# A change to a kernel

A Trainium2 kernel in Tile. Each change is traced through the code before it is run; then its result is given, and at the end why.

## The inputs

From the reference program:

~~~python
D_MODEL = 2048
BATCH = 1
SEQ = 256
DEPTH = 1
HEAD_DIM = 128
A_HEADS = 4
A_QK_DIM = 64
A_V_DIM = 2 * A_QK_DIM
B_HEADS = 4
C_HEADS = 6
C_PATTERNS = ((128, 1), (512, 4), (2048, 16))
BLOCK = 128
D_FF = 4 * D_MODEL
N_BRANCH = 3
EPS = 1e-6
NEG_INF = -1e30
A_QK_W = A_HEADS * 2 * A_QK_DIM
A_WIDTH = A_HEADS * A_V_DIM
B_WIDTH = B_HEADS * HEAD_DIM
C_WIDTH = C_HEADS * HEAD_DIM
PROJ_SPLITS = (A_QK_W, A_QK_W, A_WIDTH,
               B_WIDTH, B_WIDTH, B_WIDTH, B_HEADS,
               C_WIDTH, C_WIDTH, C_WIDTH,
               N_BRANCH * D_MODEL)
IN_COLS = sum(PROJ_SPLITS)
kernel_name = "hybrid_diff_fox_dilated_gated_block"
_drawn_inputs = setup_inputs
def setup_inputs(seed: int = 0) -> dict:
    key = jax.random.key(seed)
    ks = jax.random.split(key, 24)
    def nrm(k, shape, scale):
        return jax.random.normal(k, shape, jnp.float32) * scale
    def gain(k, shape):
        return 1.0 + 0.02 * jax.random.normal(k, shape, jnp.float32)
    return {
        "x": nrm(ks[0], (BATCH, SEQ, D_MODEL), 1.0),
        "g_mix_norm": gain(ks[1], (DEPTH, D_MODEL)),
        "w_in": nrm(ks[2], (DEPTH, D_MODEL, IN_COLS), D_MODEL ** -0.5),
        "b_forget": 2.0 + 0.1 * jax.random.normal(ks[3], (DEPTH, B_HEADS), jnp.float32),
        "b_gate": nrm(ks[4], (DEPTH, N_BRANCH * D_MODEL), 0.02),
        "g_q_a": gain(ks[5], (DEPTH, A_QK_DIM)),
        "g_k_a": gain(ks[6], (DEPTH, A_QK_DIM)),
        "lam_q1": nrm(ks[7], (DEPTH, A_QK_DIM), 0.1),
        "lam_k1": nrm(ks[8], (DEPTH, A_QK_DIM), 0.1),
        "lam_q2": nrm(ks[9], (DEPTH, A_QK_DIM), 0.1),
        "lam_k2": nrm(ks[10], (DEPTH, A_QK_DIM), 0.1),
        "g_sub_a": gain(ks[11], (DEPTH, A_V_DIM)),
        "g_q_b": gain(ks[12], (DEPTH, HEAD_DIM)),
        "g_k_b": gain(ks[13], (DEPTH, HEAD_DIM)),
        "g_q_c": gain(ks[14], (DEPTH, HEAD_DIM)),
        "g_k_c": gain(ks[15], (DEPTH, HEAD_DIM)),
        "w_up_a": nrm(ks[16], (DEPTH, A_WIDTH, D_MODEL), A_WIDTH ** -0.5),
        "w_up_b": nrm(ks[17], (DEPTH, B_WIDTH, D_MODEL), B_WIDTH ** -0.5),
        "w_up_c": nrm(ks[18], (DEPTH, C_WIDTH, D_MODEL), C_WIDTH ** -0.5),
        "w_out": nrm(ks[19], (DEPTH, D_MODEL, D_MODEL), D_MODEL ** -0.5),
        "g_ffn_norm": gain(ks[20], (DEPTH, D_MODEL)),
        "w_ff_in": nrm(ks[21], (DEPTH, D_MODEL, D_FF), D_MODEL ** -0.5),
        "w_ff_out": nrm(ks[22], (DEPTH, D_FF, D_MODEL), D_FF ** -0.5),
    }
def setup_inputs(seed=0):
    import zlib
    import numpy as np
    out = dict(_drawn_inputs(seed))
    spreads = {}
    factors = {'g_mix_norm': 3.327,
     'b_forget': 3.795,
     'b_gate': 8.0,
     'g_q_a': 6.769,
     'g_k_a': 6.814,
     'lam_k1': 30.632,
     'lam_q2': 21.847,
     'lam_k2': 32.165,
     'g_sub_a': 19.815,
     'g_q_b': 8.0,
     'g_k_b': 8.0,
     'g_q_c': 8.0,
     'g_k_c': 8.0,
     'g_ffn_norm': 3.374,
     'lam_q1': 8.0}
    for name, (base, spread) in spreads.items():
        noise = np.random.default_rng([zlib.crc32(name.encode()), seed]).standard_normal(out[name].shape)
        drawn = base * np.exp(spread * noise) if base else spread * noise
        out[name] = __import__('jax').numpy.asarray(drawn.astype(out[name].dtype))
    for name, factor in factors.items():
        out[name] = (out[name] * factor).astype(out[name].dtype)
    return out
~~~

## The kernel

This version passes the check below. Parts that the changes do not touch are left out, as marked.

~~~python
import math
from collections import deque
from contextlib import ExitStack
import numpy as np
import concourse.bass as bass
import concourse.tile as tile
from concourse import mybir
from concourse._compat import with_exitstack
F32 = mybir.dt.float32
F32R = mybir.dt.float32r
AF = mybir.ActivationFunctionType
ALU = mybir.AluOpType
AX = mybir.AxisListType
PSUM = bass.MemoryType.PSUM
P = 128
S = 256
DM = 2048
KT = DM // P
DFF = 4 * DM
AH, BH, CH = 4, 4, 6
EPS = 1e-6
NEG = -1e30
LAM_INIT = 0.8 - 0.6 * math.exp(0.0)
# ... lines 24 to 26 left out
PROJ_STRIPS = [
# ... lines 28 to 32 left out
GATE_STRIPS = [[(G0 + b * DM + c * 512, 512)] for c in range(4) for b in range(3)]
COL_STRIPS = [[(c * 512, 512)] for c in range(4)]
GA = 2
SH = 3
K1, K2 = [0, 1, 4], [2, 3, 5]
SUBS = [(0, 2), (2, 1)]
NREST = KT // GA - SH
def _order(*parts):
    return [(p, i) if p != "n" else "n" for p in parts for i in range(len(SUBS) if p != "n" else 1)]
UNIT = _order("B11", "T2", "n", "n", "T3", "n", "T1", "n", "B21", "n", "T4", "n", "B22", "n", "n", "n", "n")
UNIT_LATE = _order("n", "n", "n", "n", "n", "B11", "T2", "T3", "n", "T1", "n", "B21", "n", "T4", "B22", "n", "n")
UNIT_NORMAL = [(kg, c) for kg in range(SH, KT // GA) for c in range(2)]
V_MIX, V_FFN = 0, 16
V_QA, V_KA, V_SUB, V_QB, V_KB, V_QC, V_KC = range(32, 39)
NVEC = 39
def _strip_width(strip):
    return sum(n for _, n in strip)
def _blocked(mat, strips, g):
    k = mat.shape[0]
    out = []
    for strip in strips:
        sub = np.concatenate([mat[:, c:c + n] for c, n in strip], axis=1) if len(strip) > 1 else \
            mat[:, strip[0][0]:strip[0][0] + strip[0][1]]
        n = sub.shape[1]
        out.append(np.ascontiguousarray(sub.reshape(k // (P * g), g, P, n).transpose(0, 2, 1, 3)).reshape(-1))
    return np.concatenate(out)
def _units(mat, orders):
    w = mat.reshape(KT, P, -1, 2, 512)
    out = []
    for u, order in enumerate(orders):
        block = lambda kts, c: out.append(np.ascontiguousarray(w[kts, :, u, c].transpose(1, 0, 2)).reshape(-1))
        rest = iter(UNIT_NORMAL)
        for k in order:
            if k == "n":
                kg, c = next(rest)
                block([GA * kg + g for g in range(GA)], c)
            elif k == ("B11", 0):
                for kts, c in ((K1, 0), (K2, 1), (K1, 1), (K2, 0)):
                    block(kts, c)
    return np.concatenate(out)
@with_exitstack
def tile_block(ctx: ExitStack, tc: tile.TileContext, io):
    nc = tc.nc
    const = ctx.enter_context(tc.tile_pool(name="const", bufs=1))
    wp = ctx.enter_context(tc.tile_pool(name="wp", bufs=4))
    ps_acc = ctx.enter_context(tc.tile_pool(name="ps_acc", bufs=4, space=PSUM))
    ps_tp = ctx.enter_context(tc.tile_pool(name="ps_tp", bufs=2, space=PSUM))
    ps_sc = ctx.enter_context(tc.tile_pool(name="ps_sc", bufs=2, space=PSUM))
    ident = const.tile([P, P], F32, name="ident")
    tri = const.tile([P, 2 * P], F32, name="tri")
    vecs = const.tile([P, NVEC], F32, name="vecs")
    maskb = const.tile([P, 2 * P], F32, name="maskb")
    bf = const.tile([P, BH], F32, name="bf")
    lamv = const.tile([P, 4, 64], F32, name="lamv")
    expo = const.tile([P, 8], F32, name="expo")
    stat = const.tile([P, 2, 4], F32, name="stat")
    rstd = const.tile([P, 2], F32, name="rstd")
    lam = const.tile([P, 1], F32, name="lam")
    gsub = const.tile([P, 1], F32, name="gsub")
    stat2 = const.tile([P, 2, 4], F32, name="stat2")
    nc.scalar.dma_start(vecs, io["vecs"])
    nc.gpsimd.memset(expo, -0.5)
    nc.scalar.copy(stat2.rearrange("p a b -> p (a b)"), expo)
    def vcol(i):
        return vecs[:, i:i + 1]
    posts, attn = deque(), deque()
    def step(queue):
        try:
            next(queue[0][1])
        except StopIteration:
            queue.popleft()
    def pump():
        for queue in (posts, attn):
            if queue:
                step(queue)
    def drain(queue, label):
        while any(l == label for l, _ in queue):
            step(queue)
    plan = deque()
    for strip in PROJ_STRIPS:
        plan.extend([("w_proj", GA, _strip_width(strip))] * (KT // GA))
    plan.extend([("w_gate", GA, 512)] * (4 * KT // GA))
    for c in range(4):
        for name, nk in (("w_up_a", AH), ("w_up_b", BH), ("w_up_c", CH)):
            plan.extend([(name, GA, 512)] * (nk // GA))
        plan.extend([("w_gate", GA, 512)] * (min(3, 8 - 3 * c) * KT // GA))
    plan.extend([("w_out", GA, 512)] * (4 * KT // GA))
    def plan_units(name, orders=(UNIT, UNIT)):
        for order in orders:
            plan.extend((name, GA, 512) if k == "n" else (name, k) for k in order)
    for q in range(4):
        if q == 0:
            plan.extend([("w_ff_in", GA, 512)] * (4 * KT // GA))
            plan_units("w_ff_out", (UNIT_LATE, UNIT))
        else:
            plan_units("w_ff_in")
            plan_units("w_ff_out")
    offs = {}
    last_load = [None]
    pool = [None]
    ahead = deque()
    def wload(name, g, n, pieces=1, between=None):
        off = offs.get(name, 0)
        size = P * g * n
        offs[name] = off + size
        src = io[name][off:off + size].rearrange("(p g n) -> p g n", p=P, g=g)
        raw = wp.tile([P, g, n], F32, tag="raw", name="raw")
        hi = wp.tile([P, g, n], F32R, tag="whi", name="whi")
        lo = wp.tile([P, g, n], F32R, tag="wlo", name="wlo")
        for i in range(pieces):
            gs = slice(i * g // pieces, (i + 1) * g // pieces)
            if between and i:
                between()
            last_load[0] = nc.sync.dma_start(raw[:, gs, :], src[:, gs, :]).ins
        for i in range(pieces):
            gs = slice(i * g // pieces, (i + 1) * g // pieces)
            nc.scalar.copy(hi[:, gs, :], raw[:, gs, :])
            nc.vector.tensor_tensor(lo[:, gs, :], raw[:, gs, :], hi[:, gs, :].bitcast(F32), op=ALU.subtract)
        return hi, lo
    blocks = {}
    def uload(name, which):
        def block():
            off = offs.get(name, 0)
            size = P * SH * 512
            offs[name] = off + size
            raw = pool[0].tile([P, SH, 512], F32, tag="sraw", name="sraw")
            last_load[0] = nc.sync.dma_start(
                raw, io[name][off:off + size].rearrange("(p g n) -> p g n", p=P, g=SH)).ins
            return raw
        b = blocks
        if which == ("B11", 0):
            b.update({k: block() for k in ("B11", "B22", "B12", "B21")})
        elif which == ("T2", 0):
            b["T3"] = b.pop("B12")
            nc.vector.tensor_tensor(b["T3"], b["B22"], b["T3"], op=ALU.subtract)
            b["T2"] = pool[0].tile([P, SH, 512], F32, tag="sraw", name="sraw")
            nc.vector.tensor_tensor(b["T2"], b["B11"], b["T3"], op=ALU.add)
        elif which == ("T1", 0):
            b["T1"] = b.pop("B11")
            nc.vector.tensor_tensor(b["T1"], b["B22"], b["T2"], op=ALU.subtract)
        elif which == ("T4", 0):
            b["T4"] = b.pop("T2")
            nc.vector.tensor_tensor(b["T4"], b["B21"], b["T4"], op=ALU.subtract)
        g0, n = SUBS[which[1]]
        hi = wp.tile([P, n, 512], F32R, tag="whi", name="whi")
        lo = wp.tile([P, n, 512], F32R, tag="wlo", name="wlo")
        split_into(hi, lo, b[which[0]][:, g0:g0 + n])
        return hi, lo
    def load(dst, src):
        with tc.issue_after(last_load[0]):
            nc.sync.dma_start(dst, src)
    def wahead(depth=2, **how):
        while plan and len(ahead) <= depth:
            what = plan.popleft()
            ahead.append((what, wload(*what, **how) if len(what) == 3 else uload(*what)))
    def wnext(*what):
        wahead()
        got, tiles = ahead.popleft()
        assert got == what, (got, what)
        return tiles
    def strip_rows(name, n, nkt, xh, xl, before=None):
        acc = [ps_acc.tile([P, 512], F32, tag="acc", name="acc") for _ in range(2)]
        for kg in range(0, nkt, GA):
            if before:
                before(kg // GA)
            hi, lo = wnext(name, GA, n)
            for t in range(2):
                for xs, ws, first, last in ((xh, hi, True, False), (xl, hi, False, False), (xh, lo, False, True)):
                    for g in range(GA):
                        kt = kg + g
                        nc.tensor.matmul(
                            acc[t][:, :n], lhsT=xs(kt, t), rhs=ws[:, g, :],
                            start=(first and kt == 0), stop=(last and kt == nkt - 1),
                        )
            pump()
        return acc
    def split_into(hi, lo, src, scale=None):
        if scale is None:
            nc.scalar.copy(hi, src)
            nc.vector.tensor_tensor(lo, src, hi.bitcast(F32), op=ALU.subtract)
        else:
            nc.scalar.activation(hi, src, AF.Copy, scale=scale)
            nc.vector.scalar_tensor_tensor(lo, src, scale, hi.bitcast(F32), op0=ALU.mult, op1=ALU.subtract)
    def unit(name, sums, xh, xl, early, late, order=UNIT):
        bank, r = {}, {}
        home = {"B21": (0, 0), "T4": (0, 1), "B22": (1, 0)}
        tiles = deque(UNIT_NORMAL)
        def passes(acc, x, ws, n, first, last):
            for i, (hl, w) in enumerate(((0, ws[0]), (1, ws[0]), (0, ws[1]))):
                for g in range(n):
                    nc.tensor.matmul(acc, lhsT=x(hl, g), rhs=w[:, g, :],
                                     start=(first and i == 0 and g == 0), stop=(last and i == 2 and g == n - 1))
        def rest(c, t):
            fresh = (c, t) not in r
            if fresh:
                r[c, t] = ps_acc.tile([P, 512], F32, tag="acc", name="acc")
            return r[c, t], fresh
        for what in order:
            if what == "n":
                ws = wnext(name, GA, 512)
                kg, c = tiles.popleft()
                for t in range(2):
                    acc, fresh = rest(c, t)
                    passes(acc, lambda hl, g: (xh, xl)[hl](kg * GA + g, t), ws, GA, fresh, kg == KT // GA - 1)
                if kg == KT // GA - 1:
                    for t in range(2):
                        late(c, t, r[c, t])
            else:
                ws = wnext(name, what)
                k, (g0, n) = what[0], SUBS[what[1]]
                if k in home:
                    acc, fresh = rest(*home[k])
                else:
                    fresh = k not in bank
                    if fresh:
                        pool_, tag = (ps_sc, "sc") if len(bank) < 2 else (ps_tp, "tp")
                        bank[k] = pool_.tile([P, 512], F32, tag=tag, name="pp")
                    acc = bank[k]
                end = what[1] == len(SUBS) - 1
                passes(acc, lambda hl, g: sums[k](hl, g0 + g), ws, n, fresh, end and k not in home)
                if k == "T1" and end:
                    early(bank["B11"], bank["T2"], bank["T3"], bank["T1"])
            pump()
    mid = ExitStack()
    act = mid.enter_context(tc.tile_pool(name="act", bufs=1))
    xT = act.tile([P, KT, 2, S], F32R, name="xT")
    oT = act.tile([P, AH + BH + CH, 2, S], F32R, name="oT")
    att = ExitStack()
    ap = att.enter_context(tc.tile_pool(name="att", bufs=2))
    def xload(j, step=2):
        xt = ap.tile([P, 2, S], F32, tag="qk", name="xt", bufs=5)
        for i in range(0, 2, step):
            nc.sync.dma_start(xt[:, i:i + step, :], io["xT"][:, 2 * j + i:2 * j + i + step, :])
            for kt in range(2 * j + i, 2 * j + i + step):
                split_into(xT[:, kt, 0, :], xT[:, kt, 1, :], xt[:, kt - 2 * j, :], vcol(V_MIX + kt))
            if step == 1 and i == 0:
                yield
    def x_stats(i):
        c, t = i // 2, i % 2
        xr = ap.tile([P, 512], F32, tag="z", name="xr", bufs=4)
        load(xr, io["x"][t * P:(t + 1) * P, c * 512:(c + 1) * 512])
        sq = ap.tile([P, 512], F32, tag="sq", name="sq", bufs=1)
        nc.scalar.activation(sq, xr, AF.Square, accum_out=stat[:, t, c:c + 1])
        if i == 7:
            ss = ap.tile([P, 8], F32, tag="ss", name="ss", bufs=4)
            nc.vector.tensor_reduce(ss[:, 0:2], stat, axis=AX.X, op=ALU.add)
            nc.gpsimd.tensor_scalar(ss[:, 0:2], ss[:, 0:2], 1.0 / DM, EPS, op0=ALU.mult, op1=ALU.add)
            nc.gpsimd.tensor_tensor(rstd, ss[:, 0:2], expo[:, 0:2], op=ALU.pow)
    def small_things():
        load(ident, io["consts"][:, 0:P])
        load(tri, io["consts"][:, P:3 * P])
        load(maskb, io["consts"][:, 3 * P:5 * P])
        load(bf, io["b_forget"].to_broadcast([P, BH]))
        load(lamv.rearrange("p a b -> p (a b)"), io["lam"].to_broadcast([P, 256]))
        nc.vector.tensor_scalar(gsub, vcol(V_SUB), 1.0 - LAM_INIT, None, op0=ALU.mult)
        lp = ap.tile([P, 2, 64], F32, tag="lp", name="lp", bufs=1)
        nc.vector.tensor_tensor(lp, lamv[:, 0:2, :], lamv[:, 2:4, :], op=ALU.mult)
        ls = ap.tile([P, 8], F32, tag="ss", name="ls", bufs=4)
        nc.vector.tensor_reduce(ls[:, 0:2], lp, axis=AX.X, op=ALU.add)
        nc.scalar.activation(ls[:, 2:4], ls[:, 0:2], AF.Exp)
        nc.vector.tensor_tensor(lam, ls[:, 2:3], ls[:, 3:4], op=ALU.subtract)
        nc.vector.tensor_scalar(lam, lam, LAM_INIT, None, op0=ALU.add)
    def rows_of(tl):
        return (lambda kt, t: tl[:, kt, 0, t * P:(t + 1) * P]), (lambda kt, t: tl[:, kt, 1, t * P:(t + 1) * P])
    xh, xl = rows_of(xT)
    def pow_rsqrt(dst, src, nh, d):
        nc.gpsimd.tensor_scalar(src, src, 1.0 / d, EPS, op0=ALU.mult, op1=ALU.add)
        nc.gpsimd.tensor_tensor(dst, src, expo[:, :nh], op=ALU.pow)
    def qk_post(zs, d, parts, dst):
        nh = 512 // d
        rns = {}
        def stats(t):
            sq = ap.tile([P, 512], F32, tag="sq", name="sq", bufs=1)
            nc.vector.tensor_tensor(sq, zs[t], zs[t], op=ALU.mult)
            ss = ap.tile([P, 8], F32, tag="ss", name="ss", bufs=4)
            nc.vector.tensor_reduce(ss[:, :nh], sq.rearrange("p (h d) -> p h d", d=d), axis=AX.X, op=ALU.add)
            rns[t] = ap.tile([P, 8], F32, tag="rn", name="rn", bufs=4)
            pow_rsqrt(rns[t][:, :nh], ss[:, :nh], nh, d)
        def norm(t):
            zh = zs[t].rearrange("p (h d) -> p h d", d=d)
            nc.vector.tensor_tensor(zh, zh, rns[t][:, :nh, None].to_broadcast([P, nh, d]), op=ALU.mult)
        def turn(t):
            tp = ps_tp.tile([P, 4, P], F32, tag="tp", name="tp")
            for i in range(4):
                nc.tensor.transpose(tp[:, i, :], zs[t][:, i * P:(i + 1) * P], ident)
            for lo_, hi_, col in parts:
                nc.scalar.activation(dst[:, lo_:hi_, t * P:(t + 1) * P], tp[:, lo_:hi_, :], AF.Copy, scale=vcol(col))
# ... lines 320 to 329 left out
    def evac_rows(acc, n, tag="z", bufs=4):
        zs = []
        for t in range(2):
            z = ap.tile([P, 512], F32, tag=tag, name="zs", bufs=bufs)
            nc.scalar.activation(z[:, :n], acc[t][:, :n], AF.Copy, scale=rstd[:, t:t + 1])
            zs.append(z)
        return zs
    def qk_strip(d, parts, label):
        acc = strip_rows("w_proj", 512, KT, xh, xl)
        drain(posts, label)
        zs = evac_rows(acc, 512)
        dst = ap.tile([P, 4, S], F32, tag="qk", name="qk", bufs=5)
        posts.append((label, qk_post(zs, d, parts, dst)))
        return dst
    def v_strip(n):
        acc = strip_rows("w_proj", n, KT, xh, xl)
        v = ap.tile([P, 2, 512], F32, tag="v", name="v", bufs=3)
        nv = min(n, 512) if n != 260 else 256
        for t in range(2):
            nc.scalar.activation(v[:, t, :nv], acc[t][:, :nv], AF.Copy, scale=rstd[:, t:t + 1])
        return v, acc
    def softmax_unit(scs, bias, scale, nks):
        outs = []
        mx = ap.tile([P, 4], F32, tag="mx", name="mx", bufs=4)
        sm = ap.tile([P, 4], F32, tag="sm", name="sm", bufs=4)
        rc = ap.tile([P, 4], F32, tag="rc", name="rc", bufs=4)
        for j, (sc, b, nk) in enumerate(zip(scs, bias, nks)):
            s = ap.tile([P, 2, S], F32, tag="s", name="s", bufs=4)
# ... lines 358 to 370 left out
    def attend_a(q, k, v):
        tab = ap.tile([P, 6, S], F32, tag="tab", name="tab", bufs=2)
        load(tab[:, 0:AH, :].rearrange("p a b -> p (a b)"),
                            io["consts"][:, 5 * P:5 * P + AH * S])
        osb = [ap.tile([P, AH, P], F32, tag="o", name="o", bufs=2) for _ in range(2)]
        yield
        for hp in range(2):
            for b in range(2):
                nk = P * (b + 1)
                scs = [ps_sc.tile([P, 2, S], F32, tag="sc", name="sc") for _ in range(2)]
# ... lines 381 to 393 left out
                tp = ps_tp.tile([P, 2, 2, P], F32, tag="tp", name="tp")
# ... lines 395 to 397 left out
                pT = ap.tile([P, 2, 2, P], F32, tag="pT", name="pT", bufs=3)
                nc.scalar.copy(pT[:, :, :b + 1, :], tp[:, :, :b + 1, :])
                yield
                po = ps_sc.tile([P, 2, P], F32, tag="sc", name="po")
# ... lines 402 to 408 left out
        for b in range(2):
            sq = ap.tile([P, 512], F32, tag="sq", name="sq", bufs=1)
            of = osb[b].rearrange("p h d -> p (h d)")
            nc.vector.tensor_tensor(sq, of, of, op=ALU.mult)
            ss = ap.tile([P, 8], F32, tag="ss", name="ss", bufs=4)
            nc.vector.tensor_reduce(ss[:, :AH], sq.rearrange("p (h d) -> p h d", d=P), axis=AX.X, op=ALU.add)
            rn = ap.tile([P, 8], F32, tag="rn", name="rn", bufs=4)
# ... lines 416 to 419 left out
            tp = ps_tp.tile([P, AH, P], F32, tag="tp", name="tp")
# ... lines 421 to 425 left out
    def attend_bc(qa, ka, va, bias, heads, base):
        for u in range(heads // 2):
            hs = (2 * u, 2 * u + 1)
            s0 = ps_sc.tile([P, 2, S], F32, tag="sc", name="sc")
            s1 = ps_sc.tile([P, 2, S], F32, tag="sc", name="sc")
# ... lines 431 to 440 left out
            for i in range(2):
                tp = ps_tp.tile([P, 4, P], F32, tag="tp", name="tp")
# ... lines 443 to 445 left out
                pT = ap.tile([P, 4, P], F32, tag="pT", name="pT", bufs=3)
# ... lines 447 to 449 left out
            po = ps_sc.tile([P, 2, S], F32, tag="sc", name="po")
# ... lines 451 to 456 left out
    def attend_c(q0, qk1, k2, v0, v1):
        tab = ap.tile([P, 6, S], F32, tag="tab", name="tab", bufs=2)
        c0 = 5 * P + AH * S
        load(tab.rearrange("p a b -> p (a b)"), io["consts"][:, c0:c0 + CH * S])
        yield
        yield from attend_bc(
            lambda h: q0[:, h, :] if h < 4 else qk1[:, h - 4, :],
            lambda h: qk1[:, 2 + h, :] if h < 2 else k2[:, h - 2, :],
            lambda h, t: (v0 if h < 4 else v1)[:, t, (h % 4) * P:(h % 4 + 1) * P],
            lambda h: (tab[:, h:h + 2, P:], tab[:, h:h + 2, :]),
            CH, AH + BH,
        )
    nf = const.tile([P, 2, BH], F32, name="nf")
    nq = const.tile([P, 2, BH], F32, name="nq")
    ss2 = const.tile([P, 2], F32, name="ss2")
    const.tile([P, 104], F32, name="fill")
    def forget(zf):
        w = [ap.tile([P, 2, BH], F32, tag=f"fw{i}", name="fw", bufs=1) for i in range(5)]
# ... lines 475 to 491 left out
        pn = ps_sc.tile([P, 2, BH], F32, tag="sc", name="pn")
# ... lines 493 to 498 left out
    def attend_b(q, k, v):
        t1 = ap.tile([P, 6, S], F32, tag="tab", name="tab", bufs=2)
        t0 = ap.tile([P, BH, P], F32, tag="tab0", name="tab0", bufs=1)
        for hp in range(2):
            nfb = ap.tile([P, 2, 2, P], F32, tag="sq", name="nfb", bufs=1)
            nc.vector.tensor_copy(nfb, nf[:, :, 2 * hp:2 * hp + 2, None].to_broadcast([P, 2, 2, P]))
            yield
            pn = ps_sc.tile([P, 2, S], F32, tag="sc", name="pn")
# ... lines 507 to 520 left out
    first = xload(0, step=1)
    wahead(depth=0, pieces=2, between=lambda: next(first))
    for _ in first:
        pass
    for j in (1, 2):
        for _ in xload(j):
# ... lines 527 to 531 left out
    q0 = ap.tile([P, 4, S], F32, tag="qk", name="qk", bufs=5)
    posts.append(("c", qk_post(evac_rows(acc0, 512), P, [(0, 4, V_QC)], q0)))
    qk1 = ap.tile([P, 4, S], F32, tag="qk", name="qk", bufs=5)
    posts.append(("c", qk_post(evac_rows(acc1, 512), P, [(0, 2, V_QC), (2, 4, V_KC)], qk1)))
    k2 = qk_strip(P, [(0, 4, V_KC)], "c")
    v0, _ = v_strip(512)
    v1, acc = v_strip(260)
    zf = ap.tile([P, 2, BH], F32, tag="zf", name="zf", bufs=1)
# ... lines 540 to 546 left out
    vb, _ = v_strip(512)
# ... lines 548 to 551 left out
    va, _ = v_strip(512)
# ... lines 553 to 555 left out
    def gate_strips(n):
        for _ in range(n):
            c, b = todo.popleft()
            bias = act.tile([P, 512], F32, tag="bg", name="bgt", bufs=2)
            col = b * DM + c * 512
            load(bias, io["b_gate"][:, col:col + 512].to_broadcast([P, 512]))
            acc = strip_rows("w_gate", 512, KT, xh, xl)
            for t in range(2):
                g = act.tile([P, 512], F32, tag="gate", name="gate", bufs=8)
                nc.vector.scalar_tensor_tensor(g, acc[t], rstd[:, t:t + 1], bias, op0=ALU.mult, op1=ALU.add)
                gates[c, b, t] = g
# ... lines 567 to 571 left out
    right = out_side.enter_context(tc.tile_pool(name="right", bufs=1, side="right"))
    mT = right.tile([P, KT, 2, S], F32R, name="mT")
    right.tile([P, 120], F32, name="fill_r")
    up = ExitStack()
    upp = up.enter_context(tc.tile_pool(name="upp", bufs=2))
    up_parts = (("w_up_a", AH, 0), ("w_up_b", BH, AH), ("w_up_c", CH, AH + BH))
    def up_chunk(c):
        m = [upp.tile([P, 512], F32, tag="m", name="m", bufs=4) for _ in range(2)]
# ... lines 580 to 590 left out
        for t in range(2):
            tp = ps_tp.tile([P, 4, P], F32, tag="tp", name="tp")
            for i in range(4):
                nc.tensor.transpose(tp[:, i, :], m[t][:, i * P:(i + 1) * P], ident)
            cs = slice(t * P, (t + 1) * P)
            split_into(mT[:, 4 * c:4 * c + 4, 0, cs], mT[:, 4 * c:4 * c + 4, 1, cs], tp)
    for c in range(4):
        up_chunk(c)
        gate_strips(min(3, len(todo)))
    up.close()
    mid.close()
    ff = ctx.enter_context(tc.tile_pool(name="ff", bufs=1))
    x1 = ff.tile([P, 2, DM], F32, name="x1")
    x1T = ff.tile([P, KT, 2, S], F32R, name="x1T")
    load(x1, io["x"].rearrange("(t p) d -> p t d", p=P))
    mh, ml = rows_of(mT)
    for c in range(4):
        acc = strip_rows("w_out", 512, KT, mh, ml)
        cs = slice(c * 512, (c + 1) * 512)
        for t in range(2):
            nc.vector.tensor_tensor(x1[:, t, cs], acc[t], x1[:, t, cs], op=ALU.add)
            sq = ff.tile([P, 512], F32, tag="y", name="sq2", bufs=4)
            nc.scalar.activation(sq, x1[:, t, cs], AF.Square, accum_out=stat2[:, t, c:c + 1])
        for j in range(2):
            tp = ps_tp.tile([P, 2, S], F32, tag="tp", name="tp")
            for i in range(2):
                kt = 4 * c + 2 * j + i
                for t in range(2):
                    nc.tensor.transpose(tp[:, i, t * P:(t + 1) * P], x1[:, t, kt * P:(kt + 1) * P], ident)
            for i in range(2):
                kt = 4 * c + 2 * j + i
                split_into(x1T[:, kt, 0, :], x1T[:, kt, 1, :], tp[:, i, :], vcol(V_FFN + kt))
    nc.vector.tensor_reduce(ss2, stat2, axis=AX.X, op=ALU.add)
    nc.gpsimd.tensor_scalar(ss2, ss2, 1.0 / DM, EPS, op0=ALU.mult, op1=ALU.add)
    nc.gpsimd.tensor_tensor(ss2, ss2, expo[:, 0:2], op=ALU.pow)
    out_side.close()
    wfill = ctx.enter_context(tc.tile_pool(name="wfill", bufs=1, side="right"))
    wfill.tile([P, 120], F32, name="fill_w")
    wff = ctx.enter_context(tc.tile_pool(name="wff", bufs=6, side="right"))
    pool[0] = wff
    x1h, x1l = rows_of(x1T)
    S_USE = {"T1": 0, "T2": 1, "T3": 2, "B22": 3}
    def sums_of(a, ss):
        (a11, a12), (a21, a22) = a
        n = ss.shape[3]
        sf = ff.tile([P, 4, n, P], F32, tag="sf", name="sf", bufs=1)
        a21s = ff.tile([P, n, P], F32, tag="a21", name="a21s", bufs=1)
        nc.scalar.copy(a21s, a21)
        nc.vector.tensor_tensor(sf[:, 0], a22, a21s, op=ALU.add)
        nc.vector.tensor_tensor(sf[:, 2], a11, a21s, op=ALU.subtract)
        nc.vector.scalar_tensor_tensor(sf[:, 1], a11, -1.0, sf[:, 0], op0=ALU.mult, op1=ALU.add)
        nc.vector.tensor_tensor(sf[:, 3], a12, sf[:, 1], op=ALU.subtract)
        split_into(ss[:, 0], ss[:, 1], sf)
    def sums_for(at, ss):
        sums = {k: (lambda hl, g, i=i: ss[:, hl, i, g, :]) for k, i in S_USE.items()}
        sums["B11"] = lambda hl, g: at(K1[g], hl, slice(0, P))
        sums["B21"] = lambda hl, g: at(K2[g], hl, slice(0, P))
        sums["T4"] = lambda hl, g: at(K2[g], hl, slice(P, S))
        return sums
    def partial_sums(p1, p6, p7, p5):
        p1s = ff.tile([P, 512], F32, tag="p1", name="p1s", bufs=1)
        uu = ff.tile([P, 2, 512], F32, tag="uu", name="uu", bufs=1)
        wz = ff.tile([P, 2, 512], F32, tag="wz", name="wz", bufs=1)
        nc.scalar.copy(p1s, p1)
        nc.vector.tensor_tensor(uu[:, 0, :], p6, p1s, op=ALU.add)
        nc.vector.tensor_tensor(uu[:, 1, :], p7, uu[:, 0, :], op=ALU.add)
        nc.vector.tensor_tensor(wz, p5[:, None, :].to_broadcast([P, 2, 512]), uu, op=ALU.add)
        return p1s, uu[:, 1, :], wz
    def hidden_rows(ys, hh, ss, wait):
        for _ in range(wait):
            yield
        tps = []
        for t in range(2):
            yield
            tp = ps_tp.tile([P, 4, P], F32, tag="tp", name="tp")
            for i in range(4):
                nc.tensor.transpose(tp[:, i, :], ys[t][:, i * P:(i + 1) * P], ident)
            ts = slice(t * P, (t + 1) * P)
            split_into(hh[:, :, 0, ts], hh[:, :, 1, ts], tp)
            tps.append(tp)
        if ss is not None:
            yield
            g0, n = SUBS[ss[1]]
            sums_of([[tp[:, n * i:n * i + n, :] for i in range(2)] for tp in tps], ss[0][:, :, :, g0:g0 + n, :])
    rrow = ff.tile([P, S], F32, name="rrow")
    sx = ff.tile([P, 2, 4, SH, P], F32R, name="sx")
    scaled = []
    def scale_rows():
        tp = ps_sc.tile([P, S], F32, tag="sc", name="rr")
        for t in range(2):
            dg = ff.tile([P, P], F32, tag="a21", name="dg", bufs=1)
# ... lines 682 to 684 left out
        for g in range(0, KT, 4):
            yield
            f = wff.tile([P, 4, S], F32, tag="sraw", name="xs")
# ... lines 688 to 690 left out
            nc.vector.tensor_tensor(f, f, rrow[:, None, :].to_broadcast([P, 4, S]), op=ALU.mult)
            scaled.append(f)
    def split_rows():
        yield
        for g, f in enumerate(scaled):
            yield
            split_into(x1T[:, 4 * g:4 * g + 4, 0, :], x1T[:, 4 * g:4 * g + 4, 1, :], f)
            if g < len(SUBS):
                yield
                g0, n = SUBS[g]
                sums_of([[f[:, n * j:n * j + n, i * P:(i + 1) * P] for j in range(2)] for i in range(2)],
                        sx[:, :, :, g0:g0 + n, :])
    for q in range(4):
        hid = [ff.tile([P, 4, 2, S], F32R, tag="hid", name="hid", bufs=4) for _ in range(4)]
        ss = ff.tile([P, 2, 4, SH, P], F32R, tag="ss", name="ss", bufs=1)
        for sidx in range(4 if q == 0 else 0):
            if sidx == 1:
                attn.append(("x", scale_rows()))
            acc = strip_rows("w_ff_in", 512, KT, x1h, x1l)
            ys = []
            for t in range(2):
                y = ff.tile([P, 512], F32, tag="y", name="y", bufs=4)
                nc.scalar.activation(y, acc[t], AF.Relu, scale=ss2[:, t:t + 1])
                nc.scalar.activation(y, y, AF.Square)
                ys.append(y)
            posts.append(("h", hidden_rows(ys, hid[sidx], (ss, sidx) if sidx < len(SUBS) else None, 1)))
        for u in range(2 if q else 0):
            more = {}
            def early(*p):
                more[0, 0], more[0, 1], wz = partial_sums(*p)
                more[1, 0], more[1, 1] = wz[:, 0, :], wz[:, 1, :]
            def late(c, t, acc):
                y = ff.tile([P, 512], F32, tag="y", name="y", bufs=4)
                nc.vector.tensor_tensor(y, acc, more[c, t], op=ALU.add)
                nc.scalar.activation(y, y, AF.Relu)
                nc.scalar.activation(y, y, AF.Square)
                more["y", t] = y
                if t:
                    i = 2 * u + c
                    posts.append(("h", hidden_rows([more["y", 0], y], hid[i], (ss, i) if i < len(SUBS) else None,
                                                   0 if c else 2)))
            unit("w_ff_in", sums_for(lambda kt, hl, ts: x1T[:, kt, hl, ts], sx), x1h, x1l, early, late)
        if q == 0:
            drain(attn, "x")
            attn.append(("x", split_rows()))
        hidh = lambda kt, t: hid[kt // 4][:, kt % 4, 0, t * P:(t + 1) * P]
        hidl = lambda kt, t: hid[kt // 4][:, kt % 4, 1, t * P:(t + 1) * P]
        for u in range(2):
            cols = [slice(1024 * u + 512 * c, 1024 * u + 512 * (c + 1)) for c in range(2)]
            def early(*p):
                p1s, u3, wz = partial_sums(*p)
                nc.vector.tensor_tensor(x1[:, 0, cols[0]], p1s, x1[:, 0, cols[0]], op=ALU.add)
                nc.vector.tensor_tensor(x1[:, 1, cols[0]], u3, x1[:, 1, cols[0]], op=ALU.add)
                nc.vector.tensor_tensor(x1[:, :, cols[1]], wz, x1[:, :, cols[1]], op=ALU.add)
            def late(c, t, acc):
                nc.vector.tensor_tensor(x1[:, t, cols[c]], acc, x1[:, t, cols[c]], op=ALU.add)
                if q == 3:
                    load(io["out"][t * P:(t + 1) * P, cols[c]], x1[:, t, cols[c]])
            unit("w_ff_out", sums_for(lambda kt, hl, ts: hid[kt // 4][:, kt % 4, hl, ts], ss), hidh, hidl, early, late,
                 UNIT_LATE if (q, u) == (0, 0) else UNIT)
        drain(attn, "x")
def _consts():
    f = np.float32
    i = np.arange(P)[:, None]
    dist = (P + i - np.arange(2 * P)[None, :])
    causal = np.where(dist >= 0, f(0), f(NEG)).astype(f)
    cols = [np.eye(P, dtype=f)]
    cols.append((np.arange(P)[:, None] <= np.arange(P)[None, :]).astype(f))
    cols.append(np.ones((P, P), f))
    cols.append(causal)
    def slopes(n):
        return [f(2.0) ** (f(-8.0) * f(h) / f(n)) for h in range(1, n + 1)]
    for sl in slopes(AH):
        cols.append(np.where(dist >= 0, -sl * dist.astype(f), f(NEG)).astype(f))
    count = ((dist >= 0) & (dist <= 128)).astype(int) + ((dist >= 0) & (dist % 4 == 0)) + \
        ((dist >= 0) & (dist % 16 == 0))
    logs = np.where(count > 0, np.log(np.maximum(count, 1)), 0.0)
    for sl in slopes(CH):
        cols.append(np.where(count > 0, (-sl * dist.astype(f)).astype(np.float64) + logs, NEG).astype(f))
    return np.ascontiguousarray(np.concatenate(cols, axis=1))
def kernel(**inputs):
    import concourse.bacc as _bacc
    from concourse.bass_utils import run_bass_kernel_spmd as _run
    a = {k: np.asarray(v) for k, v in inputs.items()}
    x = a["x"][0]
    w_in = a["w_in"][0]
    rows = lambda v: v[0].reshape(KT, P).T
    two = lambda v: np.concatenate([v[0], v[0]])[:, None]
    one = lambda v: v[0][:, None]
    arrays = {
        "x": np.ascontiguousarray(x),
        "xT": np.ascontiguousarray(x.T.reshape(KT, P, S).transpose(1, 0, 2)),
        "vecs": np.ascontiguousarray(np.concatenate(
            [rows(a["g_mix_norm"]), rows(a["g_ffn_norm"]), two(a["g_q_a"]), two(a["g_k_a"]), one(a["g_sub_a"]),
             one(a["g_q_b"]), one(a["g_k_b"]), one(a["g_q_c"]), one(a["g_k_c"])], axis=1)),
        "lam": np.concatenate([a["lam_q1"], a["lam_q2"], a["lam_k1"], a["lam_k2"]], axis=1),
        "b_forget": np.ascontiguousarray(a["b_forget"]),
        "b_gate": np.ascontiguousarray(a["b_gate"]),
        "consts": _consts(),
        "w_proj": _blocked(w_in, PROJ_STRIPS, GA),
        "w_gate": _blocked(w_in, GATE_STRIPS, GA),
        "w_up_a": _blocked(a["w_up_a"][0], COL_STRIPS, GA),
        "w_up_b": _blocked(a["w_up_b"][0], COL_STRIPS, GA),
        "w_up_c": _blocked(a["w_up_c"][0], COL_STRIPS, GA),
        "w_out": _blocked(a["w_out"][0], COL_STRIPS, GA),
        "w_ff_in": np.concatenate(
            [_blocked(a["w_ff_in"][0][:, :DM], COL_STRIPS, GA), _units(a["w_ff_in"][0][:, DM:], [UNIT] * 6)]),
        "w_ff_out": np.concatenate([_units(a["w_ff_out"][0][q * DM:(q + 1) * DM], [UNIT if q else UNIT_LATE, UNIT]) for q in range(4)]),
    }
    nc = _bacc.Bacc("TRN2", target_bir_lowering=False, num_devices=1, dynamic_dma_scratch_size=4096)
    io = {}
    for name, v in arrays.items():
        io[name] = nc.dram_tensor(f"in_{name}_dram", v.shape, mybir.dt.from_np(v.dtype), kind="ExternalInput").ap()
    io["out"] = nc.dram_tensor("out_0_dram", (S, DM), F32, kind="ExternalOutput").ap()
    with tile.TileContext(nc, schedule_with_timeline_sim=True) as tc:
        tile_block(tc, io)
    r = _run(nc, [{f"in_{k}_dram": v for k, v in arrays.items()}], core_ids=[0])
    return r.results[0]["out_0_dram"].reshape(1, S, DM)
~~~

## The check

Each version is built for the chip and then run in the instruction-level simulator with its race detector on. The run must end, and the outputs must be finite and agree with the reference within bounds. A version can fail by a data race, a semaphore race, a deadlock, NaN or inf, wrong values, a read of memory that it has not written, or a refusal by the build. The simulator fills memory that was never written with NaN and refuses most reads of bytes that still belong to an earlier tile. Tile gives a tile its slot at its first write; tiles of one tag take their slots in the order in which the code first writes them, while other ready work may be reordered; a deadlock over slots is found when the kernel is built. The race detector takes semaphore waits and drains, with what follows from them, as order. Queue order serves between TensorE's matmuls and transposes, except in the row-tile case below; on another engine it does not order a compute instruction's write after an earlier compute instruction's read, whatever the distance. It also counts as data races, when nothing orders them, two engines on one PSUM bank and 32-partition quadrant, reads included; two matmuls from different row tiles of one tiling mode into one bank and quadrant; and two Pool instructions in which different Q7 cores both read or both write the same 16 partitions, the cores being counted from each operand's start partition. A wait on an engine's compute instruction covers its earlier compute instructions. Most reads of SBUF or PSUM bytes last written under another tensor's name are refused, padding included.

## Change 1, to the kernel above

~~~diff
--- before.py
+++ after.py
@@ -39,8 +39,8 @@
 NREST = KT // GA - SH
 def _order(*parts):
     return [(p, i) if p != "n" else "n" for p in parts for i in range(len(SUBS) if p != "n" else 1)]
-UNIT = _order("B11", "T2", "n", "n", "T3", "n", "T1", "n", "B21", "n", "T4", "n", "B22", "n", "n", "n", "n")
-UNIT_LATE = _order("n", "n", "n", "n", "n", "B11", "T2", "T3", "n", "T1", "n", "B21", "n", "T4", "B22", "n", "n")
+UNIT = _order("B11", "n", "n", "n", "T2", "n", "T3", "n", "T1", "n", "B21", "n", "B22", "n", "T4", "n", "n")
+BLOCKS = {"B12": (0, 1), "B11": (0, 0), "B21": (1, 0), "B22": (1, 1)}
 UNIT_NORMAL = [(kg, c) for kg in range(SH, KT // GA) for c in range(2)]
 V_MIX, V_FFN = 0, 16
 V_QA, V_KA, V_SUB, V_QB, V_KB, V_QC, V_KC = range(32, 39)
@@ -56,20 +56,12 @@
         n = sub.shape[1]
         out.append(np.ascontiguousarray(sub.reshape(k // (P * g), g, P, n).transpose(0, 2, 1, 3)).reshape(-1))
     return np.concatenate(out)
-def _units(mat, orders):
-    w = mat.reshape(KT, P, -1, 2, 512)
-    out = []
-    for u, order in enumerate(orders):
-        block = lambda kts, c: out.append(np.ascontiguousarray(w[kts, :, u, c].transpose(1, 0, 2)).reshape(-1))
-        rest = iter(UNIT_NORMAL)
-        for k in order:
-            if k == "n":
-                kg, c = next(rest)
-                block([GA * kg + g for g in range(GA)], c)
-            elif k == ("B11", 0):
-                for kts, c in ((K1, 0), (K2, 1), (K1, 1), (K2, 0)):
-                    block(kts, c)
-    return np.concatenate(out)
+def _unit_rest(mat):
+    w = mat.reshape(KT // GA, GA, P, -1, 2, 512).transpose(3, 0, 4, 2, 1, 5)
+    return np.concatenate([u[kg, c].reshape(-1) for u in w for kg, c in UNIT_NORMAL])
+def _unit_blocks(mat):
+    w = mat.reshape(KT, P, -1, 2, 512).transpose(2, 3, 1, 0, 4)
+    return np.concatenate([u[c][:, (K1, K2)[h]].reshape(-1) for u in w for h, c in BLOCKS.values()])
 @with_exitstack
 def tile_block(ctx: ExitStack, tc: tile.TileContext, io):
     nc = tc.nc
@@ -117,13 +109,15 @@
             plan.extend([(name, GA, 512)] * (nk // GA))
         plan.extend([("w_gate", GA, 512)] * (min(3, 8 - 3 * c) * KT // GA))
     plan.extend([("w_out", GA, 512)] * (4 * KT // GA))
-    def plan_units(name, orders=(UNIT, UNIT)):
-        for order in orders:
-            plan.extend((name, GA, 512) if k == "n" else (name, k) for k in order)
+    units = []
+    def plan_units(name, count=2):
+        for _ in range(count):
+            units.append((name + "_blocks", sum(n == name + "_blocks" for n, _ in units)))
+            plan.extend((name, GA, 512) if k == "n" else (name, k) for k in UNIT)
     for q in range(4):
         if q == 0:
-            plan.extend([("w_ff_in", GA, 512)] * (4 * KT // GA))
-            plan_units("w_ff_out", (UNIT_LATE, UNIT))
+            plan.extend([("w_ff_in", GA, 512)] * (4 * KT // GA) + [("w_ff_out", GA, 512)] * (2 * KT // GA))
+            plan_units("w_ff_out", 1)
         else:
             plan_units("w_ff_in")
             plan_units("w_ff_out")
@@ -149,34 +143,46 @@
             nc.scalar.copy(hi[:, gs, :], raw[:, gs, :])
             nc.vector.tensor_tensor(lo[:, gs, :], raw[:, gs, :], hi[:, gs, :].bitcast(F32), op=ALU.subtract)
         return hi, lo
-    blocks = {}
+    blocks, ready, done = {}, {}, [0]
+    def fetch(u, n):
+        if u == len(units):
+            return
+        name, at = units[u]
+        size = P * SH * 512
+        got = ready.setdefault(u, {})
+        for i, k in enumerate(list(BLOCKS)[len(got):n], len(got)):
+            off = (at * len(BLOCKS) + i) * size
+            got[k] = pool[0].tile([P, SH, 512], F32, tag="sraw", name="sraw")
+            last_load[0] = nc.sync.dma_start(
+                got[k], io[name][off:off + size].rearrange("(p g n) -> p g n", p=P, g=SH)).ins
     def uload(name, which):
-        def block():
-            off = offs.get(name, 0)
-            size = P * SH * 512
-            offs[name] = off + size
-            raw = pool[0].tile([P, SH, 512], F32, tag="sraw", name="sraw")
-            last_load[0] = nc.sync.dma_start(
-                raw, io[name][off:off + size].rearrange("(p g n) -> p g n", p=P, g=SH)).ins
-            return raw
-        b = blocks
+        b, u = blocks, done[0]
+        k, last = which[0], which[1] == len(SUBS) - 1
         if which == ("B11", 0):
-            b.update({k: block() for k in ("B11", "B22", "B12", "B21")})
+            fetch(u, len(BLOCKS))
+            b.update(ready.pop(u))
         elif which == ("T2", 0):
             b["T3"] = b.pop("B12")
             nc.vector.tensor_tensor(b["T3"], b["B22"], b["T3"], op=ALU.subtract)
             b["T2"] = pool[0].tile([P, SH, 512], F32, tag="sraw", name="sraw")
             nc.vector.tensor_tensor(b["T2"], b["B11"], b["T3"], op=ALU.add)
+            fetch(u + 1, 1)
         elif which == ("T1", 0):
             b["T1"] = b.pop("B11")
             nc.vector.tensor_tensor(b["T1"], b["B22"], b["T2"], op=ALU.subtract)
-        elif which == ("T4", 0):
-            b["T4"] = b.pop("T2")
-            nc.vector.tensor_tensor(b["T4"], b["B21"], b["T4"], op=ALU.subtract)
         g0, n = SUBS[which[1]]
         hi = wp.tile([P, n, 512], F32R, tag="whi", name="whi")
         lo = wp.tile([P, n, 512], F32R, tag="wlo", name="wlo")
-        split_into(hi, lo, b[which[0]][:, g0:g0 + n])
+        split_into(hi, lo, b[k][:, g0:g0 + n])
+        if last:
+            if k == "B21":
+                b["T4"] = b.pop("T2")
+                nc.vector.tensor_tensor(b["T4"], b["B21"], b["T4"], op=ALU.subtract)
+            if k in ("T3", "T1", "B21"):
+                fetch(u + 1, {"T3": 2, "T1": 3, "B21": 4}[k])
+            if k == "T4":
+                done[0] += 1
+                b.clear()
         return hi, lo
     def load(dst, src):
         with tc.issue_after(last_load[0]):
@@ -213,7 +219,7 @@
         else:
             nc.scalar.activation(hi, src, AF.Copy, scale=scale)
             nc.vector.scalar_tensor_tensor(lo, src, scale, hi.bitcast(F32), op0=ALU.mult, op1=ALU.subtract)
-    def unit(name, sums, xh, xl, early, late, order=UNIT):
+    def unit(name, sums, xh, xl, early, late):
         bank, r = {}, {}
         home = {"B21": (0, 0), "T4": (0, 1), "B22": (1, 0)}
         tiles = deque(UNIT_NORMAL)
@@ -227,7 +233,7 @@
             if fresh:
                 r[c, t] = ps_acc.tile([P, 512], F32, tag="acc", name="acc")
             return r[c, t], fresh
-        for what in order:
+        for what in UNIT:
             if what == "n":
                 ws = wnext(name, GA, 512)
                 kg, c = tiles.popleft()
@@ -700,6 +706,8 @@
                 g0, n = SUBS[g]
                 sums_of([[f[:, n * j:n * j + n, i * P:(i + 1) * P] for j in range(2)] for i in range(2)],
                         sx[:, :, :, g0:g0 + n, :])
+    ET = mybir.EngineType
+    ctx.enter_context(tc.manual_schedule(engines={ET.PE, ET.DVE, ET.Activation, ET.SP}))
     for q in range(4):
         hid = [ff.tile([P, 4, 2, S], F32R, tag="hid", name="hid", bufs=4) for _ in range(4)]
         ss = ff.tile([P, 2, 4, SH, P], F32R, tag="ss", name="ss", bufs=1)
@@ -735,7 +743,12 @@
             attn.append(("x", split_rows()))
         hidh = lambda kt, t: hid[kt // 4][:, kt % 4, 0, t * P:(t + 1) * P]
         hidl = lambda kt, t: hid[kt // 4][:, kt % 4, 1, t * P:(t + 1) * P]
-        for u in range(2):
+        for c in range(0 if q else 2):
+            acc = strip_rows("w_ff_out", 512, KT, hidh, hidl)
+            cs = slice(c * 512, (c + 1) * 512)
+            for t in range(2):
+                nc.vector.tensor_tensor(x1[:, t, cs], acc[t], x1[:, t, cs], op=ALU.add)
+        for u in range(0 if q else 1, 2):
             cols = [slice(1024 * u + 512 * c, 1024 * u + 512 * (c + 1)) for c in range(2)]
             def early(*p):
                 p1s, u3, wz = partial_sums(*p)
@@ -746,8 +759,7 @@
                 nc.vector.tensor_tensor(x1[:, t, cols[c]], acc, x1[:, t, cols[c]], op=ALU.add)
                 if q == 3:
                     load(io["out"][t * P:(t + 1) * P, cols[c]], x1[:, t, cols[c]])
-            unit("w_ff_out", sums_for(lambda kt, hl, ts: hid[kt // 4][:, kt % 4, hl, ts], ss), hidh, hidl, early, late,
-                 UNIT_LATE if (q, u) == (0, 0) else UNIT)
+            unit("w_ff_out", sums_for(lambda kt, hl, ts: hid[kt // 4][:, kt % 4, hl, ts], ss), hidh, hidl, early, late)
         drain(attn, "x")
 def _consts():
     f = np.float32
@@ -794,8 +806,13 @@
         "w_up_c": _blocked(a["w_up_c"][0], COL_STRIPS, GA),
         "w_out": _blocked(a["w_out"][0], COL_STRIPS, GA),
         "w_ff_in": np.concatenate(
-            [_blocked(a["w_ff_in"][0][:, :DM], COL_STRIPS, GA), _units(a["w_ff_in"][0][:, DM:], [UNIT] * 6)]),
-        "w_ff_out": np.concatenate([_units(a["w_ff_out"][0][q * DM:(q + 1) * DM], [UNIT if q else UNIT_LATE, UNIT]) for q in range(4)]),
+            [_blocked(a["w_ff_in"][0][:, :DM], COL_STRIPS, GA), _unit_rest(a["w_ff_in"][0][:, DM:])]),
+        "w_ff_in_blocks": _unit_blocks(a["w_ff_in"][0][:, DM:]),
+        "w_ff_out": np.concatenate(
+            [_blocked(a["w_ff_out"][0][:DM, :1024], COL_STRIPS[:2], GA), _unit_rest(a["w_ff_out"][0][:DM, 1024:])]
+            + [_unit_rest(a["w_ff_out"][0][q * DM:(q + 1) * DM]) for q in range(1, 4)]),
+        "w_ff_out_blocks": np.concatenate(
+            [_unit_blocks(a["w_ff_out"][0][q * DM:(q + 1) * DM, 0 if q else 1024:]) for q in range(4)]),
     }
     nc = _bacc.Bacc("TRN2", target_bir_lowering=False, num_devices=1, dynamic_dma_scratch_size=4096)
     io = {}
~~~

### Trace

1. Hunks in order.
 - `UNIT` is reordered, `UNIT_LATE` is dropped, and `BLOCKS` names four (half, column) pairs.
 - `_units` becomes `_unit_rest` and `_unit_blocks` on the host.
 - `plan_units` now records `units`. For q = 0 the plan gives 32 `w_ff_in` items, 16 plain `w_ff_out` items and one unit.
 - `uload` gets `fetch`, which prefetches the next unit's blocks into tag `sraw` (6 slots). T4 is formed at the end of B21.
 - `unit` loops over `UNIT`.
 - `tc.manual_schedule(engines={PE, DVE, Activation, SP})` is entered before the q loop.
 - For q = 0 two `strip_rows("w_ff_out", ...)` replace unit 0.
 - Four DRAM arrays are repacked: `w_ff_in`, `w_ff_out` and two `_blocks` arrays.

2. Host layout of blocks. `mat.reshape(KT, P, -1, 2, 512).transpose(2, 3, 1, 0, 4)` is (unit, c, p, kt, n), so `u[c][:, (K1, K2)[h]]` is [128, 3, 512], flattened p g n. `fetch` reads `"(p g n) -> p g n"` with g = 3, at `(at * 4 + i) * P * SH * 512`. The i-th key is the i-th of `BLOCKS`: B12 = (K1, c1), B11 = (K1, c0), B21 = (K2, c0), B22 = (K2, c1). The old code paired B11, B22, B12, B21 with (K1,0), (K2,1), (K1,1), (K2,0), which is the same assignment. Closed.

3. Host layout of the rest. `transpose(3, 0, 4, 2, 1, 5)` gives (u, kg, c, p, g, n), and `u[kg, c]` is p g n, as `wload` reads it. The order is `UNIT_NORMAL`, (3,0), (3,1) to (7,1), ten tiles. The new `UNIT` has 3+1+1+1+1+1+2 = 10 "n". `w_ff_out` holds two blocked strips (16 tiles), ten tiles for columns 1024 on, then six units of ten. The plan reads 16 + 10 + 60. `w_ff_in` has 32 + 60. Block counts are 6 units for `w_ff_in` and 1+6 = 7 for `w_ff_out`, and `at` counts earlier units of the same name, giving 0..5 and 0..6. The plan's pair per item equals what `wnext` asserts. Closed.

4. Does `fetch` index correctly? First trip: done = 0, `fetch(0, 4)` takes all four. At ("T2",0) `fetch(1, 1)` takes B12 of unit 1; at T3's end 2, T1's end 3, B21's end 4. At the next ("B11",0), `done[0]` is already 1 because T4's last sub was traced; `fetch(1, 4)` has an empty slice and `ready.pop(1)` holds four. Last unit: u = 12, `fetch(13, ...)` meets `u == len(units)`, 13, and returns. Closed by that test.

5. Are block contents right at each use? T3 = B22 - B12 in place; T2 = B11 + T3; T1 = B22 - T2 in B11's tile, after B11's split. T4 = B21 - T2 in T2's tile: T2's split and T1's read are both traced earlier. B22 is not overwritten and is split after B21. T4 is split last, then `b.clear()`. The in-place operations keep one tile name, and Tile orders the earlier reads before the overwrites. Values stay the same.

6. `sraw` slots. Unit 0: four blocks, T2 is five, next B12 is six. The seventh, next B11, is written at T3's end: T3's last split precedes it in the trace, so that slot is releasable. Next B21 follows T1's last split; next B22 follows B21's split and T4's formation. Live then: B22, T4 and four next blocks, six. Next unit: T2 takes a slot after B22's split, and the following B12 one after T4's split. Every release depends on instructions traced earlier. Before unit 0, `scale_rows` holds four slots in `scaled`. `split_rows` needs 8 steps, while ("B11",0) is loaded at the `wnext` of strip item 14, after 14 pumps. So all four were last read earlier in the trace. Closed.

7. Can fixed program order lock? With four queues in written order, a cycle needs a wait on something traced later, which only a slot wait can supply.
 - `whi`/`wlo`/`raw`, 4 slots: `wahead` keeps three, and the fourth belongs to an item whose matmuls are already traced.
 - `ps_acc`, 4: the `r` tiles are read by `late` at items 22 and 23, and the next unit's first "n" is item 2. Strips use two at a time, read at once.
 - `ps_sc`: B11 and T2 banks are read by `early` at item 12, before the next B11.
 - `p1`, `uu`, `wz`, one slot each: `late` reads them at items 22, 23, before the next `early` at item 12 of the following unit.

8. `ps_tp`, 2 slots, is shared by T3, T1 and `hidden_rows`. Items: B11 0-1, n 2-4, T2 5-6, n 7, T3 8-9, n 10, T1 11-12. Post A is appended at item 22 with wait 2: its steps are pumps 22, 23, 0, then transposes at 1 and 2, sums at 3. Post B: yield at 4, transposes at 5 and 6, sums at 7. T3's first write is item 8, after pump 7. So T3 never sits between B's two tiles. Without `ss` the posts end at pump 5. T3 and T1 are both freed by `early`. Closed by the pump count.

9. Are `hid` and `ss` written before `w_ff_out` reads them? For q > 0, hid[2] is written at pumps 1 and 2, first read by kg 4 at item 4. hid[3] is done at pump 5, first read by kg 6 at item 13. hid[0], hid[1] and `ss` come from pumps of the second `w_ff_in` unit. For q = 0, hid[3] is written by four pumps of the first `w_ff_out` strip and read at kg group 6. `y` has four slots: A's and B's pairs, read by pump 6. Closed.

10. PSUM flags. (3,0) and (3,1) at items 2, 3 make all four `r` tiles fresh; B21, B22, T4 then add with start False. T4 ends at item 21, before n8 with stop at 22; B22 ends before n9. `early` precedes both `late` calls. Each group has its own bank tile. Closed.

11. q = 0 output columns. Strips add to x1 columns 0 to 1023, and the loop `range(0 if q else 1, 2)` runs u = 1 for the others. Only q = 3 stores, after `late`. `split_rows` rewrites x1T after the last `w_ff_in` strip's matmuls, and Tile tracks that overwrite. It ends before q = 1 reads `sx`. Parts of `scale_rows` are left out and not judged; its steps were all taken by the pumps of the `w_ff_in` strips, ahead of `drain(attn, "x")`.

12. Legality: `fetch` is a plain SP DMA between equal [128, 3, 512] fp32 shapes; no pool grows. How `manual_schedule` behaves is not settled here, so an unknown remains there.

13. Weighing. No step found a fault. The riskiest new accesses are the prefetch DMAs into `sraw` under fixed order, closed by the last reads of the old tiles, which are traced before each `fetch`; next is the T3 bank, closed by its move to item 8. The forecast is a pass, with a residual risk of a lock from the fixed order.

Verdict before the run: it passes the check (chance of passing: 82 in 100).

### Result

The version passed the check. It also gave the right result on a Trainium2 chip.

## Why change 1 passed

A near version deadlocked:

~~~text
DeadlockException: Deadlock detected!
Tile sraw_6433 (needed by I-6434, InstDMACopy from kernel.py::160) is waiting for a slot of tag 'sraw' (without tag= or offset=, a tile's tag is its name) of pool 'wff' (bufs=6); all of that tag's slots are held by sraw_6367, sraw_6369, xs_5919, xs_5972, xs_6020, xs_6059.
If the tiles on a line above must be live at the same time, raise bufs= for their tag or give some of them another tag.
  line 823, in kernel: with tile.TileContext(nc, schedule_with_timeline_sim=True) as tc:
~~~

From that version to this one (the hunks that bear on the fault; 5 others are left out):

~~~diff
--- before.py
+++ after.py
@@ -112,15 +111,12 @@
     plan.extend([("w_out", GA, 512)] * (4 * KT // GA))
     units = []
-    def plan_units(name, orders=(UNIT, UNIT)):
-        for order in orders:
+    def plan_units(name, count=2):
+        for _ in range(count):
             units.append((name + "_blocks", sum(n == name + "_blocks" for n, _ in units)))
-            plan.extend((name, GA, 512) if k == "n" else (name, k) for k in order)
+            plan.extend((name, GA, 512) if k == "n" else (name, k) for k in UNIT)
     for q in range(4):
         if q == 0:
-            plan.extend([("w_ff_in", GA, 512)] * (4 * KT // GA))
-            plan.append(("first", 2))
-            at = len(plan)
-            plan_units("w_ff_out", (UNIT_LATE, UNIT))
-            plan.insert(at + 3, ("first", 4))
+            plan.extend([("w_ff_in", GA, 512)] * (4 * KT // GA) + [("w_ff_out", GA, 512)] * (2 * KT // GA))
+            plan_units("w_ff_out", 1)
         else:
             plan_units("w_ff_in")
@@ -195,7 +191,4 @@
         while plan and len(ahead) <= depth:
             what = plan.popleft()
-            if what[0] == "first":
-                fetch(0, what[1])
-                continue
             ahead.append((what, wload(*what, **how) if len(what) == 3 else uload(*what)))
     def wnext(*what):
@@ -751,5 +744,10 @@
         hidh = lambda kt, t: hid[kt // 4][:, kt % 4, 0, t * P:(t + 1) * P]
         hidl = lambda kt, t: hid[kt // 4][:, kt % 4, 1, t * P:(t + 1) * P]
-        for u in range(2):
+        for c in range(0 if q else 2):
+            acc = strip_rows("w_ff_out", 512, KT, hidh, hidl)
+            cs = slice(c * 512, (c + 1) * 512)
+            for t in range(2):
+                nc.vector.tensor_tensor(x1[:, t, cs], acc[t], x1[:, t, cs], op=ALU.add)
+        for u in range(0 if q else 1, 2):
             cols = [slice(1024 * u + 512 * c, 1024 * u + 512 * (c + 1)) for c in range(2)]
             def early(*p):
~~~

The riskiest place is tag `sraw`: six slots hold both the four `xs` tiles kept in `scaled` and the blocks of the first Strassen unit. The `xs` tiles are freed only by `split_rows`, which is traced in eight pump steps.

Here the plan puts sixteen plain `w_ff_out` items, `[("w_ff_out", GA, 512)] * (2 * KT // GA)`, ahead of the unit. `("B11", 0)` is therefore loaded at the `wnext` of strip item 14, after 14 pumps. All four splits and both `sums_of` calls are already traced when `fetch(u, len(BLOCKS))` writes its four tiles.

The near version fetched early: `("first", 2)` before the unit and `("first", 4)` inserted three items in. The second is popped at the `wnext` of unit item 1, after one pump, when `split_rows` has only reached its first `yield`. The message shows exactly this: two `sraw` and four `xs` tiles hold all six slots, and the third block's DMA waits.

The cycle is likely, since the message names only the slots. Under `manual_schedule` the next weight DMA stands behind that DMA on SP. Its `nc.scalar.copy` stands on Activation before the splits that would free `xs`. The rule is the check's slot rule plus traced order, from message and code.

The trace in hindsight. The forecast was right. Step 6 decided it: eight `split_rows` steps against 14 pumps before `("B11",0)` is loaded, which is the margin the near version lacked.

One step is false. Step 9 says hid[3] is "first read by kg 6 at item 13". The "n" items are 2, 3, 4, 7, 10, 13, 16, 19, 22, 23, so item 13 is kg 5, c 1, and kg 6 is first read at item 16. The writes end at pump 5, so the conclusion stands.

Step 12 left the behaviour of `manual_schedule` open; the pass settles that this order builds without a lock. Step 11 set aside the left-out part of `scale_rows`, and the pass shows no fault there.

To carry over. When prefetches share a tag with tiles that a pumped generator frees, under a fixed engine order, count the pumps traced before each new tile's first write and compare them with the steps that free the old tiles.
